# A change to a kernel

A Trainium2 kernel in Tile for eight cores. Each change is traced through the code before it is run; then its result is given, and at the end why.

## The reference

~~~python
import jax, jax.numpy as jnp
from jax import lax
import numpy as np
D_MODEL = 1024
BATCH = 1
SEQ = 512
DEPTH = 1
POOL_WINDOWS = (2, 4, 8, 16)
POOL_GROUPS = len(POOL_WINDOWS)
POOL_WIDTH = D_MODEL
POOL_GROUP = POOL_WIDTH // POOL_GROUPS
SGU_CHUNK = 128
SGU_WIDTH = D_MODEL
SGU_HEADS = 8
SGU_HEAD_DIM = SGU_WIDTH // SGU_HEADS
N_BRANCHES = 2
IN_WIDTH = POOL_WIDTH + 2 * SGU_WIDTH + N_BRANCHES * D_MODEL
D_FF = 2816
CONV_WIDTH = 3
PLE_DIM = 256
EPS = 1e-6
kernel_name = "hybrid_pool_sgu_convffn_ple"
def rmsnorm(x, g):
    xf = x.astype(jnp.float32)
    y = xf * lax.rsqrt(jnp.mean(xf * xf, axis=-1, keepdims=True) + EPS)
    return (y * g.astype(jnp.float32)).astype(x.dtype)
def pool_mixer(h, w_pool, pool_scale):
    T = h.shape[1]
    hf = h.astype(jnp.float32)
    c = jnp.cumsum(hf, axis=1)
    t = jnp.arange(T)
    outs = []
    for gi, w in enumerate(POOL_WINDOWS):
        sl = slice(gi * POOL_GROUP, (gi + 1) * POOL_GROUP)
        cg = c[..., sl]
        prev = jnp.pad(cg, ((0, 0), (w, 0), (0, 0)))[:, :T]
        cnt = jnp.minimum(t + 1, w).astype(jnp.float32)[None, :, None]
        outs.append((cg - prev) / cnt - hf[..., sl])
    pooled = jnp.stack(outs, axis=2).astype(h.dtype)
    y = jnp.einsum('btgc,gcd->btgd', pooled, w_pool)
    return y.reshape(h.shape) * pool_scale
def spatial_gating(z_uv, sgu_norm, w_spatial, b_spatial):
    B, T, _ = z_uv.shape
    z = jax.nn.gelu(z_uv, approximate=False)
    u, v = z[..., :SGU_WIDTH], z[..., SGU_WIDTH:]
    v = rmsnorm(v, sgu_norm)
    nc = T // SGU_CHUNK
    v = v.reshape(B, nc, SGU_CHUNK, SGU_HEADS, SGU_HEAD_DIM)
    mask = jnp.tril(jnp.ones((SGU_CHUNK, SGU_CHUNK), dtype=w_spatial.dtype))
    ws = w_spatial * mask[None]
    mixed = jnp.einsum('hts,bnshd->bnthd', ws, v)
    mixed = mixed + jnp.transpose(b_spatial)[None, None, :, :, None]
    return u * mixed.reshape(B, T, SGU_WIDTH)
def conv_ffn(h, w_up, conv_w, conv_b, w_down):
    T = h.shape[1]
    up = h @ w_up
    up_pad = jnp.pad(up, ((0, 0), (CONV_WIDTH - 1, 0), (0, 0)))
    conv = conv_b
    for k in range(CONV_WIDTH):
        conv = conv + conv_w[k] * up_pad[:, k:k + T]
    a, b = conv[..., :D_FF], conv[..., D_FF:]
    return (jax.nn.gelu(a, approximate=False) * b) @ w_down
def setup_float32(seed: int = 0) -> dict:
    key = jax.random.key(0)
    ks = jax.random.split(key, 24)
    f32 = jnp.float32
    L, D = DEPTH, D_MODEL
    def nrm(k, shape, scale):
        return jax.random.normal(k, shape, f32) * scale
    def gain(k, shape):
        return 1.0 + 0.05 * jax.random.normal(k, shape, f32)
    return {
        "x": nrm(ks[0], (BATCH, SEQ, D), 1.0),
        "p": nrm(ks[1], (DEPTH, BATCH, SEQ, PLE_DIM), 1.0),
        "mix_norm": gain(ks[2], (L, D)),
        "w_in": nrm(ks[3], (L, D, IN_WIDTH), D ** -0.5),
        "w_pool": nrm(ks[4], (L, POOL_GROUPS, POOL_GROUP, POOL_GROUP), POOL_GROUP ** -0.5),
        "pool_scale": gain(ks[5], (L, POOL_WIDTH)),
        "sgu_norm": gain(ks[6], (L, SGU_WIDTH)),
        "w_spatial": nrm(ks[7], (L, SGU_HEADS, SGU_CHUNK, SGU_CHUNK), 0.5 * SGU_CHUNK ** -0.5),
        "b_spatial": gain(ks[8], (L, SGU_HEADS, SGU_CHUNK)),
        "w_branch_a": nrm(ks[9], (L, POOL_WIDTH, D), POOL_WIDTH ** -0.5),
        "w_branch_b": nrm(ks[10], (L, SGU_WIDTH, D), SGU_WIDTH ** -0.5),
        "w_out": nrm(ks[11], (L, D, D), D ** -0.5),
        "ffn_norm": gain(ks[12], (L, D)),
        "w_up": nrm(ks[13], (L, D, 2 * D_FF), D ** -0.5),
        "conv_w": nrm(ks[14], (L, CONV_WIDTH, 2 * D_FF), CONV_WIDTH ** -0.5),
        "conv_b": nrm(ks[15], (L, 2 * D_FF), 0.02),
        "w_down": nrm(ks[16], (L, D_FF, D), D_FF ** -0.5),
        "ple_norm": gain(ks[17], (L, D)),
        "w_ple_gate": nrm(ks[18], (L, D, D), D ** -0.5),
        "w_ple": nrm(ks[19], (L, PLE_DIM, D), PLE_DIM ** -0.5),
        "final_norm": gain(ks[20], (D,)),
    }
def reference_float32(x, p, mix_norm, w_in, w_pool, pool_scale, sgu_norm, w_spatial, b_spatial,
              w_branch_a, w_branch_b, w_out, ffn_norm, w_up, conv_w, conv_b, w_down,
              ple_norm, w_ple_gate, w_ple, final_norm):
    o_uv = POOL_WIDTH
    o_gate = POOL_WIDTH + 2 * SGU_WIDTH
    for i in range(DEPTH):
        h = rmsnorm(x, mix_norm[i])
        z = h @ w_in[i]
        z_pool = z[..., :o_uv]
        z_uv = z[..., o_uv:o_gate]
        z_gate = z[..., o_gate:]
        y_a = pool_mixer(z_pool, w_pool[i], pool_scale[i]) @ w_branch_a[i]
        y_b = spatial_gating(z_uv, sgu_norm[i], w_spatial[i], b_spatial[i]) @ w_branch_b[i]
        gates = jax.nn.sigmoid(z_gate.astype(jnp.float32)).astype(x.dtype)
        g_a, g_b = gates[..., :D_MODEL], gates[..., D_MODEL:]
        x = x + (g_a * y_a + g_b * y_b) @ w_out[i]
        h = rmsnorm(x, ffn_norm[i])
        x = x + conv_ffn(h, w_up[i], conv_w[i], conv_b[i], w_down[i])
        gate = jax.nn.sigmoid((rmsnorm(x, ple_norm[i]) @ w_ple_gate[i]).astype(jnp.float32)).astype(x.dtype)
        x = x + gate * (p[i] @ w_ple[i])
    return rmsnorm(x, final_norm)
_drawn_inputs = setup_float32
def setup_float32(seed=0):
    import zlib
    import numpy as np
    out = dict(_drawn_inputs(seed))
    spreads = {}
    factors = {'sgu_norm': 22.593,
     'b_spatial': 3.796,
     'conv_b': 4.319,
     'ple_norm': 74.622,
     'pool_scale': 4.297,
     'ffn_norm': 3.277}
    for name, (base, spread) in spreads.items():
        noise = np.random.default_rng([zlib.crc32(name.encode()), seed]).standard_normal(out[name].shape)
        drawn = base * np.exp(spread * noise) if base else spread * noise
        out[name] = __import__('jax').numpy.asarray(drawn.astype(out[name].dtype))
    for name, factor in factors.items():
        out[name] = (out[name] * factor).astype(out[name].dtype)
    return out
def setup_inputs():
    return {k: jnp.asarray(v).astype(jnp.bfloat16) for k, v in setup_float32(0).items()}
def reference(**inputs):
    out = reference_float32(**{k: v.astype(jnp.float32) for k, v in inputs.items()})
    return jax.tree.map(lambda v: v.astype(jnp.bfloat16), out)
~~~

## The kernel

This version passes the check below.

~~~python
from contextlib import ExitStack
import numpy as np
import ml_dtypes
from concourse import mybir
import concourse.bass as bass
from concourse.libnrt import logical_to_physical_core_id, get_dma_mask_from_physical, PhysicalAddress
ALL = ("core_a", "core_b", "hbm")
def input_shard_spec():
    pair = ("core_a", "core_b")
    return {
        "x": (None, "hbm", None),
        "p": (None, None, ALL, None),
        "w_pool": (None, pair, None, None),
        "pool_scale": (None, pair),
        "sgu_norm": (None, pair),
        "w_spatial": (None, pair, None, None),
        "b_spatial": (None, pair, None),
        "w_branch_a": (None, None, "hbm"),
        "w_branch_b": (None, None, "hbm"),
        "w_out": (None, None, "hbm"),
        "w_down": (None, ALL, None),
    }
def core_tables():
    t = np.zeros((8, 128, 296), np.float32)
    for core in range(8):
        th = core % 2
        w = 2 << (core // 2)
        for n in range(2):
            for s in range(128):
                for o in range(128):
                    if 0 <= o - s < w:
                        t[core, s, n * 128 + o] = 1.0 / (min(o + 1, w) if n == 0 and th == 0 else w)
                t[core, s, n * 128 + s] -= 1.0
        for o in range(16):
            for s in range(128):
                if o + 128 - s < w:
                    t[core, s, 256 + o] = 1.0 / w
            for s in range(16):
                if th and o + 16 - s < w:
                    t[core, s, 272 + o] = 1.0 / w
        t[core, :, 288 + th::2] = 1.0
    return t.astype(ml_dtypes.bfloat16)
def kernel(tc, ins, outs):
    nc = tc.nc
    bf = mybir.dt.bfloat16
    f32 = mybir.dt.float32
    i32 = mybir.dt.int32
    AF = mybir.ActivationFunctionType
    OP = mybir.AluOpType
    AX = mybir.AxisListType
    G = [list(range(8))]
    ds = bass.ds
    EPS = 1e-6
    tab_d = nc.inline_tensor(core_tables(), name="core_tab")
    id_d = nc.inline_tensor(np.eye(128, dtype=ml_dtypes.bfloat16), name="ident_tab")
    with tc.sbuf_pool(name="sb", bufs=1) as sb, tc.psum_pool(name="ps", bufs=8) as ps, ExitStack() as stack:
        def T(shape, dt, name, tag=None, bufs=None):
            return sb.tile(shape, dt, name=name, tag=tag or name, bufs=bufs)
        def P(shape, dt, name):
            return ps.tile(shape, dt, name=name, tag="bank")
        xh = T([16, 1024], bf, "xh")
        xo = T([128, 512], bf, "xo")
        vall = T([128, 8, 2], f32, "vall")
        rab = T([128, 8, 4, 64], bf, "rab")
        grc = T([128, 8, 2, 64], bf, "grc")
        mp = [T([128, 2, 128], bf, "mp%d" % i) for i in range(2)]
        xall = [T([128, 8, 256], bf, "xall%d" % i) for i in range(2)]
        s1all = T([128, 8, 1], f32, "s1all")
        drcv = [T([128, 8, 2, 64], bf, "drcv%d" % i) for i in range(4)]
        oall = T([64, 8, 1024], bf, "oall")
        received = [xh, xo, vall, rab, grc, *mp, *xall, s1all, *drcv, oall]
        cc = stack.enter_context(tc.collective(replica_groups=G, shared_outs=[t[:] for t in received], sems=len(received)))
        sems = list(cc.sems)
        stack.enter_context(tc.manual_schedule())
        def arms():
            for arm in tc.SwitchCoreId([mybir.EngineType.Pool], n=512):
                lg = arm.logical
                def phys(rank):
                    return logical_to_physical_core_id((lg - lg % 8 + rank) % 128, arm.node_id_4, trn_type="TRN2")
                def send(out, in_, recv, to):
                    dst = phys(to)
                    mask = get_dma_mask_from_physical(arm.pa.phys, dst)
                    cc.remote_dma(out, in_, remote_sem=recv, pid=PhysicalAddress.from_phys(dst).pnc,
                                  routing_id=arm.pa.rid, dma_engine_mask=mask)
                    return bin(mask).count("1")
                total = sum(bin(get_dma_mask_from_physical(phys(q), phys(0))).count("1") for q in range(8))
                yield lg % 8, send, total
        def to_partner(out, in_):
            recv = sems.pop()
            for me, send, _ in arms():
                n = send(out, in_, recv, me ^ 1)
            return lambda: cc.wait_inc(recv, n, acquire=[out])
        def bcast(out, in_, **pattern):
            recv = sems.pop()
            inc = cc.remote_dma_broadcast_einops(out, in_, remote_sem=recv, **pattern)
            return lambda: cc.wait_inc(recv, inc, acquire=[out])
        def after(load, inst):
            tc.add_manual_dep(load.ins, inst.ins.name,
                              mybir.DependencyInfo(mybir.DependencyClass.Sync, mybir.DependencyReason.DATA),
                              reason="load order")
            return load
        xs = T([128, 2, 1024], bf, "xs")
        ident = T([128, 128], bf, "ident")
        mrow = T([8, 128], bf, "mrow")
        nc.scalar.dma_start(out=ident[:], in_=id_d[:, :])
        nc.sync.dma_start(out=xs[:, 0, :], in_=ins["x"][0, 0:128, :])
        nc.sync.dma_start(out=mrow[:], in_=ins["mix_norm"][0].rearrange("(k p) -> k p", p=128))
        nc.sync.dma_start(out=xs[:, 1, :], in_=ins["x"][0, 128:256, :])
        nc.scalar.preload_act_table(AF.Gelu)
        pid = nc.sync.partition_id()
        th = pid % 2
        tg = pid // 2
        wv = T([128, 8, 256], bf, "wv")
        wp = T([128, 8, 256], bf, "wp")
        wu = T([128, 8, 256], bf, "wu")
        wga = T([128, 8, 2, 128], bf, "wga")
        wgb = T([128, 8, 2, 128], bf, "wgb")
        w_in_v = ins["w_in"][0].rearrange("(k p) c -> p k c", p=128)
        w_gate_v = ins["w_in"][0].rearrange("(k p) (s h c) -> p k s h c", p=128, s=5, h=2)
        tab = T([128, 296], bf, "tab")
        wpool = T([128, 2, 256], bf, "wpool")
        crow = T([8, 352], bf, "crow")
        for w, off in ((wv, 2048), (wp, 0), (wu, 1024)):
            nc.sync.dma_start(out=w[:], in_=w_in_v[:, :, ds(off + tg * 256, 256)])
            if off == 2048:
                nc.sync.dma_start(out=tab[:], in_=tab_d[ds(pid, 1), :, :].rearrange("a p c -> p (a c)"))
        nc.sync.dma_start(out=crow[0:6, :], in_=ins["conv_w"][0].rearrange("k (h c) -> (k h) c", h=2)[:, ds(pid * 352, 352)])
        nc.sync.dma_start(out=crow[6:8, :], in_=ins["conv_b"][0].rearrange("(h c) -> h c", h=2)[:, ds(pid * 352, 352)])
        nc.sync.dma_start(out=wpool[:], in_=ins["w_pool"][0, 0].rearrange("(i p) c -> p i c", p=128))
        ws = T([128, 2, 128], bf, "ws")
        nc.gpsimd.dma_start(out=ws[:], in_=ins["w_spatial"][0].rearrange("h t s -> t h s"))
        bsp = T([128, 2, 128], bf, "bsp")
        nc.gpsimd.dma_start(out=bsp[:].rearrange("p h t -> p (h t)"),
                            in_=ins["b_spatial"][0].rearrange("(o h) t -> o (h t)", o=1).to_broadcast([128, 256]))
        tril = T([128, 128], bf, "tril")
        nc.gpsimd.memset(tril[:], 1.0)
        nc.gpsimd.affine_select(out=tril[:], in_=tril[:], compare_op=OP.is_ge, fill=0.0, base=0,
                                pattern=[[1, 128]], channel_multiplier=-1)
        recv = sems.pop()
        for me, send, _ in arms():
            g, a = me // 2, me % 2
            rows = xs[(g % 2) * 64:(g % 2) * 64 + 64, g // 2, :]
            n = send(xh[:], xs[112:128, 1, :], recv, me ^ 1)
            n += send(xo[a * 64:(a + 1) * 64, :], rows[:, (1 - a) * 512:(2 - a) * 512], recv, me ^ 1)
            n += send(xo[a * 64:(a + 1) * 64, :], rows[:, a * 512:(a + 1) * 512], recv, me)
        cc.wait_inc(recv, n, acquire=[xh[:], xo[:]])
        vrow = T([28, 128], bf, "vrow")
        for i, n in enumerate(("ffn_norm", "ple_norm", "final_norm")):
            src = ins[n]
            src = src[0, :] if len(src.shape) == 2 else src[:]
            nc.gpsimd.dma_start(out=vrow[i * 8:(i + 1) * 8, :], in_=src.rearrange("(k p) -> k p", p=128))
        for i, n in enumerate(("pool_scale", "sgu_norm")):
            nc.gpsimd.dma_start(out=vrow[24 + 2 * i:26 + 2 * i, :], in_=ins[n][0].rearrange("(k p) -> k p", p=128))
        ss = T([128, 2], f32, "ss")
        ssh = T([16, 1], f32, "ssh")
        ones = T([128, 128], bf, "ones")
        nc.vector.memset(ones[:], 1.0)
        onesf = T([128, 128], f32, "onesf")
        nc.vector.memset(onesf[:], 1.0)
        epst = T([128, 1], f32, "epst")
        nc.vector.memset(epst[:], EPS)
        def warm(n, w=128):
            q = P([128, 128], f32, "warm")
            for _ in range(n):
                nc.tensor.matmul(q[:, 0:w], lhsT=ones[:], rhs=ones[:, 0:w], start=True, stop=True)
        def rsqrt_steps(out, x, tag):
            sh = list(x.shape)
            a = T(sh, f32, tag + "_a")
            b = T(sh, f32, tag + "_b")
            v = nc.vector
            yield v.tensor_scalar(a[:].bitcast(i32), x[:].bitcast(i32), 1, None, op0=OP.logical_shift_right)
            yield v.tensor_scalar(out[:].bitcast(i32), a[:].bitcast(i32), -1.0, float(0x5F3759DF), op0=OP.mult, op1=OP.add)
            for _ in range(2):
                yield v.tensor_tensor(b[:], out[:], out[:], op=OP.mult)
                yield v.scalar_tensor_tensor(b[:], b[:], -0.5, x[:], op0=OP.mult, op1=OP.mult)
                yield v.scalar_tensor_tensor(out[:], b[:], 1.5, out[:], op0=OP.add, op1=OP.mult)
        def rsqrt(out, x, tag):
            for _ in rsqrt_steps(out, x, tag):
                pass
        warm(22)
        xT = T([128, 8, 272], bf, "xT")
        junk = T([128, 1024], bf, "junk")
        junk2 = T([128, 1024], bf, "junk2")
        KD = 5
        nc.vector.scalar_tensor_tensor(junk2[:], xs[:, 0, :], 1.0, xs[:, 0, :], op0=OP.mult, op1=OP.mult,
                                       accum_out=ss[:, 0:1])
        nc.scalar.activation(junk[:], xs[:, 1, :], AF.Square, accum_out=ss[:, 1:2])
        gmix = T([128, 8], f32, "gmix")
        for t in range(2):
            xp = P([128, 8, 128], bf, "xp")
            for k in range(8):
                nc.tensor.transpose(xp[:, k, :], xs[:, t, k * 128:(k + 1) * 128], ident[:])
            if t == 0:
                identf = T([128, 128], f32, "identf")
                nc.vector.tensor_copy(identf[:], ident[:])
                mps = P([128, 8], bf, "mps")
                nc.tensor.transpose(mps[:], mrow[:], ident[0:8, 0:8])
                nc.vector.tensor_copy(gmix[:], mps[:])
            nc.vector.tensor_tensor(xT[:, 0:KD, t * 128:(t + 1) * 128], xp[:, 0:KD, :],
                                    gmix[:, 0:KD].unsqueeze(2).to_broadcast([128, KD, 128]), op=OP.mult)
            for k in range(KD, 8):
                nc.scalar.activation(xT[:, k, t * 128:(t + 1) * 128], xp[:, k, :], AF.Copy, scale=gmix[:, k:k + 1])
        ms = T([128, 2], f32, "ms")
        nc.vector.tensor_scalar(ms[:], ss[:], 1.0 / 1024, EPS, op0=OP.mult, op1=OP.add)
        r = T([128, 2], f32, "r")
        rsqrt(r, ms, "r")
        def ztok(w, nm):
            q = [P([128, 256], f32, nm + str(t)) for t in range(2)]
            for t in range(2):
                for k in range(8):
                    nc.tensor.matmul(q[t][:], lhsT=xT[:, k, t * 128:(t + 1) * 128], rhs=w[:, k, :],
                                     start=(k == 0), stop=(k == 7))
            return q
        vg = T([128, 2, 256], bf, "vg")
        vss = T([128, 2], f32, "vss")
        dg = T([128, 4, 128], f32, "dg")
        vq = ztok(wv, "vq")
        for t in range(2):
            nc.vector.tensor_scalar(dg[:, t, :], identf[:], r[:, t:t + 1], None, op0=OP.mult)
        for t in range(2):
            gel = nc.scalar.activation(vg[:, t, :], vq[t][:], AF.Gelu, scale=r[:, t:t + 1])
            nc.vector.scalar_tensor_tensor(junk2[:, 0:256], vg[:, t, :], 1.0, vg[:, t, :], op0=OP.mult, op1=OP.mult,
                                           accum_out=vss[:, t:t + 1])
        vsnd = T([128, 8, 2], f32, "vsnd")
        nc.vector.tensor_tensor(vsnd[:], vss[:].unsqueeze(1).to_broadcast([128, 8, 2]),
                                tab[:, 288:296].unsqueeze(2).to_broadcast([128, 8, 2]), op=OP.mult)
        got_v = bcast(vall[:], vsnd[:], rearrange="R p S f -> S p R f")
        got_v()
        for i, w in enumerate((wga, wgb)):
            for h in range(2):
                ld = nc.sync.dma_start(out=w[:, :, h], in_=w_gate_v[:, :, 3 + i, h, ds(tg * 128, 128)])
                if i == h == 0:
                    after(ld, gel)
        w_ba = T([128, 8, 512], bf, "w_ba")
        w_bb = T([128, 8, 512], bf, "w_bb")
        def load_branch(n, w):
            v = ins[n][0].rearrange("(k p) c -> p k c", p=128)
            return [nc.sync.dma_start(out=w[:, h * 4:h * 4 + 4, :], in_=v[:, h * 4:h * 4 + 4, :]) for h in range(2)]
        load_branch("w_branch_a", w_ba)
        rbq = P([128, 256], f32, "rbq")
        for t in range(2):
            nc.tensor.matmul(rbq[:, t * 128:(t + 1) * 128], lhsT=onesf[:], rhs=dg[:, t, :], start=True, stop=True)
        rb = T([128, 256], f32, "rb")
        nc.scalar.activation(rb[:], rbq[:], AF.Copy)
        nc.scalar.activation(junk[0:16, :], xh[:], AF.Square, accum_out=ssh[:])
        def zc(w, nm, between=None):
            q = P([128, 2, 256], f32, nm)
            for j in range(2):
                for k in range(8):
                    nc.tensor.matmul(q[:, j, :], lhsT=w[:, k, j], rhs=xT[:, k, 0:256], start=(k == 0), stop=(k == 7))
                if j == 0 and between:
                    between()
            return q
        def scaled(q, nm):
            z = T([128, 2, 256], f32, nm + "_s", tag="zc", bufs=2)
            last = nc.vector.tensor_tensor(z[:], q[:], rb[:].unsqueeze(1).to_broadcast([128, 2, 256]), op=OP.mult)
            return z, last
        hp = P([128, 8, 16], bf, "hp")
        for k in range(8):
            nc.tensor.transpose(hp[:, k, :], xh[:, k * 128:(k + 1) * 128], ident[0:16, 0:16])
        nc.vector.tensor_tensor(xT[:, :, 256:272], hp[:], gmix[:].unsqueeze(2).to_broadcast([128, 8, 16]), op=OP.mult)
        zq = ztok(wp, "zq")
        uq = zc(wu[:].rearrange("p k (j c) -> p k j c", j=2), "uq")
        zhq = P([16, 256], f32, "zhq")
        for k in range(8):
            nc.tensor.matmul(zhq[:], lhsT=xT[:, k, 256:272], rhs=wp[:, k, :], start=(k == 0), stop=(k == 7))
        wsp = P([128, 2, 128], bf, "wsp")
        wsT = T([128, 2, 128], bf, "wsT")
        for j in range(2):
            nc.tensor.transpose(wsp[:, j, :], ws[:, j, :], ident[:])
        zpool = T([128, 2, 256], bf, "zpool")
        u = T([128, 2, 256], bf, "u")
        nc.vector.tensor_tensor(wsT[:], wsp[:], tril[:].unsqueeze(1).to_broadcast([128, 2, 128]), op=OP.mult)
        vsum = T([128, 2], f32, "vsum")
        msh = T([16, 1], f32, "msh")
        rv = T([128, 2], f32, "rv")
        rh = T([16, 1], f32, "rh")
        nc.vector.tensor_reduce(vsum[:], vall[:].rearrange("p r f -> p f r"), axis=AX.X, op=OP.add)
        nc.vector.tensor_scalar(msh[:], ssh[:], 1.0 / 1024, EPS, op0=OP.mult, op1=OP.add)
        nc.vector.tensor_scalar(vsum[:], vsum[:], 1.0 / 1024, EPS, op0=OP.mult, op1=OP.add)
        for i, _ in enumerate(zip(rsqrt_steps(rv, vsum, "rv"), rsqrt_steps(rh, msh, "rh"))):
            if i in (1, 4):
                nc.vector.tensor_scalar(zpool[:, i // 4, :], zq[i // 4][:], r[:, i // 4:i // 4 + 1], None, op0=OP.mult)
        vn = T([128, 2, 256], bf, "vn")
        for t in range(2):
            nc.vector.tensor_scalar(vn[:, t, :], vg[:, t, :], rv[:, t:t + 1], None, op0=OP.mult)
        uz, _ = scaled(uq, "uz")
        nc.scalar.activation(u[:], uz[:], AF.Gelu)
        sab = T([128, 8, 4, 64], bf, "sab")
        sabv = sab[:].rearrange("p (g h) x i -> p h x g i", h=2)
        mx = P([128, 2, 256], f32, "mx")
        for j in range(2):
            for n in range(2):
                nc.tensor.matmul(mx[:, j, n * 128:(n + 1) * 128], lhsT=vn[:, n, j * 128:(j + 1) * 128], rhs=wsT[:, j, :],
                                 start=True, stop=True)
        vps = P([128, 28], bf, "vps")
        nc.tensor.transpose(vps[:], vrow[:], ident[0:28, 0:28])
        vcol = T([128, 28], f32, "vcol")
        nc.scalar.activation(vcol[:], vps[:], AF.Copy)
        gffn, gple, gfin = (vcol[:, i * 8:i * 8 + 8] for i in range(3))
        zh = T([16, 256], bf, "zh")
        nc.vector.tensor_scalar(zh[:], zhq[:], rh[:, 0:1], None, op0=OP.mult)
        mxs = T([128, 2, 256], f32, "mxs")
        for j in range(2):
            nc.vector.scalar_tensor_tensor(
                mxs[:, j, :].rearrange("p (n t) -> p n t", n=2), mx[:, j, :].rearrange("p (n t) -> p n t", n=2),
                vcol[:, 26 + j:27 + j], bsp[:, j, :].unsqueeze(1).to_broadcast([128, 2, 128]), op0=OP.mult, op1=OP.add)
        nc.vector.tensor_tensor(sabv[:, 0, 2:4], mxs[:].rearrange("p j (g i) -> p j g i", i=64),
                                u[:].rearrange("p j (g i) -> p j g i", i=64), op=OP.mult)
        pT = P([128, 2, 256], f32, "pT")
        pTs = T([128, 2, 256], bf, "pTs")
        for j in range(2):
            c = slice(j * 128, (j + 1) * 128)
            nc.tensor.matmul(pT[:, j, 0:128], lhsT=zpool[:, 0, c], rhs=tab[:, 0:128], start=True, stop=False)
            nc.tensor.matmul(pT[:, j, 0:16], lhsT=zh[:, c], rhs=tab[0:16, 272:288], start=False, stop=True)
            nc.tensor.matmul(pT[:, j, 128:256], lhsT=zpool[:, 1, c], rhs=tab[:, 128:256], start=True, stop=False)
            nc.tensor.matmul(pT[:, j, 128:144], lhsT=zpool[:, 0, c], rhs=tab[:, 256:272], start=False, stop=True)
        nc.scalar.activation(pTs[:], pT[:], AF.Copy)
        gout = T([128, 8, 2, 64], bf, "gout")
        goutv = gout[:].rearrange("p (g h) k i -> p k h g i", h=2)
        aq = P([128, 2, 256], f32, "aq")
        def pool_mm():
            for j in range(2):
                for i in range(2):
                    nc.tensor.matmul(aq[:, j, :], lhsT=wpool[:, i, j * 128:(j + 1) * 128], rhs=pTs[:, i, :],
                                     start=(i == 0), stop=(i == 1))
        gaq = zc(wga, "gaq", pool_mm)
        aev = [nc.scalar.activation(sabv[:, 0, j], aq[:, j, :].rearrange("p (g i) -> p g i", i=64), AF.Copy,
                                    scale=vcol[:, 24 + j:25 + j]) for j in range(2)]
        nc.vector.tensor_copy(sabv[:, 1], sabv[:, 0])
        after(load_branch("w_branch_b", w_bb)[0], aev[1])
        bcast(rab[:], sab[:], rearrange="R p S x i -> S p R x i")()
        gaz, _ = scaled(gaq, "gaz")
        nc.scalar.activation(goutv[:, 0], gaz[:].rearrange("p h (g i) -> p h g i", i=64), AF.Tanh, scale=0.5)
        gbq = zc(wgb, "gbq")
        gbz, _ = scaled(gbq, "gbz")
        gb_done = nc.scalar.activation(goutv[:, 1], gbz[:].rearrange("p h (g i) -> p h g i", i=64), AF.Tanh, scale=0.5)
        bcast(grc[:], gout[:], rearrange="R p S k i -> S p R k i")()
        w_o = T([128, 8, 512], bf, "w_o")
        for i, h in enumerate((th, 1 - th)):
            ld = nc.sync.dma_start(out=w_o[:, i * 4:i * 4 + 4, :],
                                   in_=ins["w_out"][0, ds(h * 512, 512), :].rearrange("(k p) c -> p k c", p=128))
            if i == 0:
                after(ld, gb_done)
        xop = P([128, 4, 128], bf, "xop")
        for k in range(4):
            nc.tensor.transpose(xop[:, k, :], xo[:, k * 128:(k + 1) * 128], ident[:])
        xoT = T([128, 4, 128], bf, "xoT")
        nc.vector.tensor_copy(xoT[:], xop[:])
        rabv = rab[:].rearrange("p (q a) x i -> p q x a i", a=2)
        def branch(w, br, nm):
            q = P([128, 4, 128], f32, nm)
            for kh in range(2):
                for n in range(4):
                    for k in range(kh * 4, kh * 4 + 4):
                        nc.tensor.matmul(q[:, n, :], lhsT=w[:, k, n * 128:(n + 1) * 128],
                                         rhs=rabv[:, k // 2, br * 2 + k % 2], start=(kh == n == k == 0), stop=(n == 3 and k == 7))
            return q
        cps = P([128, 3, 8], bf, "cps")
        for j in range(3):
            n = 128 if j < 2 else 96
            nc.tensor.transpose(cps[0:n, j, :], crow[:, j * 128:j * 128 + n], ident[0:8, 0:8])
        cv = T([128, 3, 8], f32, "cv")
        nc.scalar.activation(cv[:, 0:2, :], cps[:, 0:2, :], AF.Copy)
        nc.scalar.activation(cv[0:96, 2, :], cps[0:96, 2, :], AF.Copy)
        dgc = T([96, 2, 3, 96], bf, "dgc")
        for s in range(2):
            for tap in range(3):
                nc.scalar.activation(dgc[:, s, tap, :], ident[0:96, 0:96], AF.Copy,
                                     scale=cv[0:96, 2, 2 * tap + s:2 * tap + s + 1])
        gk = grc[:].rearrange("p (q a) k i -> p q k a i", a=2)
        def v4(x):
            return x.rearrange("p q (a i) -> p q a i", a=2)
        w_up = T([128, 2, 2, 2, 2, 352], bf, "w_up")
        upv = ins["w_up"][0].rearrange("(h i j p) (s c) -> p i h j s c", p=128, h=2, i=2, s=2)
        def load_up(i, h, gate=None):
            for j in range(2):
                ld = nc.sync.dma_start(out=w_up[:, i, h, j], in_=upv[:, i, h, j, :, ds(pid * 352, 352)])
                if j == 0 and gate is not None:
                    after(ld, gate)
        def fold_norm(i, h, j, eng):
            k = h * 4 + i * 2 + j
            if eng is nc.scalar:
                eng.activation(w_up[:, i, h, j], w_up[:, i, h, j], AF.Copy, scale=gffn[:, k:k + 1])
            else:
                eng.tensor_scalar(w_up[:, i, h, j], w_up[:, i, h, j], gffn[:, k:k + 1], None, op0=OP.mult)
        load_up(0, 0)
        load_up(0, 1)
        ya = branch(w_ba, 0, "ya")
        yb = branch(w_bb, 1, "yb")
        ma = T([128, 4, 128], f32, "ma")
        nc.vector.scalar_tensor_tensor(v4(ma[:]), gk[:, :, 0], 1.0, v4(ya[:]), op0=OP.add, op1=OP.mult)
        mb = T([128, 4, 128], f32, "mb")
        mo = [T([128, 2, 128], bf, "mo%d" % i) for i in range(2)]
        for i in range(2):
            s = slice(2 * i, 2 * i + 2)
            nc.vector.scalar_tensor_tensor(v4(mb[:, s, :]), gk[:, s, 1], 1.0, v4(yb[:, s, :]), op0=OP.add, op1=OP.mult)
            mo_done = nc.vector.tensor_tensor(mo[i][:], ma[:, s, :], mb[:, s, :], op=OP.add)
            to_partner(mp[i][:], mo[i][:])()
        load_up(1, 0, mo_done)
        oq = [P([128, 2, 128], f32, "oq%d" % i) for i in range(2)]
        x1 = [T([128, 2, 128], bf, "x1_%d" % i) for i in range(2)]
        sq1 = T([128, 4, 128], bf, "sq1")
        def out_mm(i, ks):
            for k in ks:
                src = (mo if k < 4 else mp)[(k % 4) // 2]
                for n in range(2):
                    c = (i * 2 + n) * 128
                    nc.tensor.matmul(oq[i][:, n, :], lhsT=w_o[:, k, c:c + 128], rhs=src[:, k % 2, :],
                                     start=(k == n == 0), stop=(n == 1 and k == 7))
        for i in range(2):
            out_mm(i, range(4))
        for h in range(2):
            for j in range(2):
                fold_norm(0, h, j, nc.scalar)
        for i in range(2):
            out_mm(i, range(4, 8))
            x1i = nc.vector.scalar_tensor_tensor(x1[i][:], oq[i][:], 0.5, xoT[:, 2 * i:2 * i + 2, :], op0=OP.mult, op1=OP.add)
            nc.scalar.activation(sq1[:, 2 * i:2 * i + 2, :], x1[i][:], AF.Square)
            bcast(xall[i][:], x1[i][:].rearrange("p j t -> p (j t)"), repeat="R p f -> S p R f")()
            if i:
                load_up(1, 1, x1i)
        st1 = P([128, 1], f32, "st1")
        for k in range(4):
            nc.tensor.matmul(st1[:], lhsT=sq1[:, k, :], rhs=ones[:, 0:1], start=(k == 0), stop=(k == 3))
        s1 = T([128, 1], f32, "s1")
        nc.vector.tensor_scalar(s1[:], st1[:], 1.0 / 1024, EPS / 2, op0=OP.mult, op1=OP.add)
        bcast(s1all[:], s1[:], repeat="R p f -> S p R f")()
        pm = T([64, 256], bf, "pm")
        nc.sync.dma_start(out=pm[:], in_=ins["p"][0, 0])
        w_dn = T([128, 3, 1024], bf, "w_dn")
        nc.sync.dma_start(out=w_dn[:, 0:2, :], in_=ins["w_down"][0, 0:256, :].rearrange("(k p) c -> p k c", p=128))
        nc.sync.dma_start(out=w_dn[0:96, 2, :], in_=ins["w_down"][0, 256:352, :])
        xres = T([128, 8, 64], bf, "xres")
        for i in range(2):
            for h in range(2):
                nc.sync.dma_start(
                    out=xres[:, h * 4 + i * 2:h * 4 + i * 2 + 2, :],
                    in_=xall[i][:, ds((pid % 4) * 2 + h, 1), :].rearrange("p o (j t) -> p (o j) t", j=2)[:, :, ds((pid // 4) * 64, 64)])
        w_ple = T([128, 2, 1024], bf, "w_ple")
        nc.sync.dma_start(out=w_ple[:], in_=ins["w_ple"][0].rearrange("(k p) c -> p k c", p=128))
        w_g = T([128, 8, 1024], bf, "w_g")
        gv = ins["w_ple_gate"][0].rearrange("(k p) c -> p k c", p=128)
        for h in range(2):
            nc.sync.dma_start(out=w_g[:, :, h * 512:(h + 1) * 512], in_=gv[:, :, h * 512:(h + 1) * 512])
        for h in range(2):
            fold_norm(1, h, 0, nc.scalar)
            fold_norm(1, h, 1, nc.vector)
        def up_mm(q, j, s, i):
            n = 128 if j < 2 else 96
            for h in range(2):
                for jj in range(2):
                    nc.tensor.matmul(q[0:n].rearrange("p (a g i) -> p a g i", a=2, g=4),
                                     lhsT=w_up[:, i, h, jj, s, j * 128:j * 128 + n],
                                     rhs=xall[i][:].rearrange("p (g h) (j a i) -> p h j a g i", h=2, j=2, a=2)[:, h, jj],
                                     start=(i == h == jj == 0), stop=(i == h == jj == 1))
        uq = {(j, s): P([128, 512], f32, "uq%d%d" % (j, s)) for j in range(2) for s in range(2)}
        warm(20)
        for s in range(2):
            up_mm(uq[0, s], 0, s, 0)
        for s in range(2):
            up_mm(uq[0, s], 0, s, 1)
        for s in range(2):
            up_mm(uq[1, s], 1, s, 0)
        ms1 = T([128, 4], f32, "ms1")
        sv = s1all[:].rearrange("p (g h) f -> p g (h f)", h=2)
        nc.vector.tensor_tensor(ms1[:], sv[:, :, 0], sv[:, :, 1], op=OP.add)
        r1 = T([128, 4], f32, "r1")
        rsqrt(r1, ms1, "r1")
        nc.vector.tensor_tensor(dg[:], identf[:].unsqueeze(1).to_broadcast([128, 4, 128]),
                                r1[:].unsqueeze(2).to_broadcast([128, 4, 128]), op=OP.mult)
        r1q = P([128, 2, 4, 64], f32, "r1q")
        for g in range(4):
            nc.tensor.matmul(r1q[:, :, g, :], lhsT=onesf[:], rhs=dg[:, g, :], start=True, stop=True)
        r1b = T([128, 512], f32, "r1b")
        nc.scalar.activation(r1b[:], r1q[:].rearrange("p a g i -> p (a g i)"), AF.Copy)
        fT = T([128, 3, 512], bf, "fT")
        tiles = [(j, s) for j in range(3) for s in range(2)]
        ups, cs, gs = {}, {}, {}
        def rows(i):
            return 128 if tiles[i][0] < 2 else 96
        def scale_up(i, q):
            n = rows(i)
            ups[i] = sb.tile([128, 512], f32, name="up", bufs=3)
            nc.vector.tensor_tensor(ups[i][0:n], q[0:n], r1b[0:n], op=OP.mult)
        def tap2(i):
            n, (j, s) = rows(i), tiles[i]
            cs[i] = sb.tile([128, 512], f32, name="c", bufs=3)
            nc.scalar.activation(cs[i][0:n], ups[i][0:n], AF.Identity, scale=cv[0:n, j, 4 + s:5 + s], bias=cv[0:n, j, 6 + s:7 + s])
        def taps(i):
            n, (j, s) = rows(i), tiles[i]
            for tap, d in ((2, 1), (0, 2)):
                nc.vector.scalar_tensor_tensor(cs[i][0:n, d:], ups[i][0:n, 0:512 - d], cv[0:n, j, tap + s:tap + s + 1],
                                               cs[i][0:n, d:], op0=OP.mult, op1=OP.add)
        upb = T([128, 2, 514], bf, "upb")
        nc.vector.memset(upb[:, :, 0:2], 0.0)
        def diag_taps(s):
            q = P([128, 512], f32, "cq%d" % s)
            for tap in range(3):
                nc.tensor.matmul(q[0:96], lhsT=dgc[:, s, tap, :], rhs=upb[0:96, s, tap:tap + 512],
                                 start=(tap == 0), stop=(tap == 2))
            return q
        def gelu(i):
            gs[i] = sb.tile([128, 512], f32, name="g", bufs=2)
            nc.scalar.activation(gs[i][0:rows(i)], cs[i][0:rows(i)], AF.Gelu)
        def product(i, eng):
            n, j = rows(i), tiles[i][0]
            eng.tensor_tensor(fT[0:n, j, :], gs[i - 1][0:n], cs[i][0:n], op=OP.mult)
        for i in (2, 3):
            up_mm(uq[tiles[i]], *tiles[i], 1)
        for i in (4, 5):
            uq[tiles[i]] = P([128, 512], f32, "uq%d" % i)
            up_mm(uq[tiles[i]], *tiles[i], 0)
            up_mm(uq[tiles[i]], *tiles[i], 1)
        for i in range(4):
            scale_up(i, uq[tiles[i]])
            tap2(i)
            if i:
                taps(i - 1)
                if i % 2:
                    gelu(i - 1)
                else:
                    product(i - 1, nc.gpsimd)
        nc.vector.tensor_tensor(upb[0:96, 0, 2:], uq[2, 0][0:96], r1b[0:96], op=OP.mult)
        taps(3)
        product(3, nc.gpsimd)
        nc.vector.tensor_tensor(upb[0:96, 1, 2:], uq[2, 1][0:96], r1b[0:96], op=OP.mult)
        ca = diag_taps(0)
        gs[4] = sb.tile([128, 512], f32, name="g", bufs=2)
        nc.scalar.activation(gs[4][0:96], ca[0:96], AF.Gelu, bias=cv[0:96, 2, 6:7])
        ppp = P([128, 2, 64], bf, "ppp")
        for k in range(2):
            nc.tensor.transpose(ppp[:, k, :], pm[:, k * 128:(k + 1) * 128], ident[0:64, 0:64])
        ppT = T([128, 2, 64], bf, "ppT")
        nc.scalar.activation(ppT[:], ppp[:], AF.Copy)
        plq = P([128, 8, 64], f32, "plq")
        for n in range(8):
            for k in range(2):
                nc.tensor.matmul(plq[:, n, :], lhsT=w_ple[:, k, n * 128:(n + 1) * 128], rhs=ppT[:, k, :],
                                 start=(k == 0), stop=(k == 1))
        tail = T([128, 4, 8, 64], f32, "tail", tag="w_bb")
        pl, gz, gt, x3 = (tail[:, i] for i in range(4))
        nc.scalar.activation(pl[:], plq[:], AF.Copy, scale=0.5)
        def bc(g, i=0, n=8):
            return g[:, i:i + n].unsqueeze(2).to_broadcast([128, n, 64])
        HV = (slice(0, 4), slice(4, 8))
        dsnds = T([128, 4, 8, 2, 64], bf, "dsnd", tag="w_ba")
        sq2 = T([128, 8, 64], bf, "sq2")
        h3 = T([128, 8, 64], bf, "h3")
        dq = {}
        def down(c, js):
            for j in js:
                n = 128 if j < 2 else 96
                nc.tensor.matmul(dq[c][:], lhsT=w_dn[0:n, j, c * 128:(c + 1) * 128], rhs=fT[0:n, j, :],
                                 start=(j == 0), stop=(j == 2))
        ND = 5
        for c in range(ND):
            dq[c] = P([128, 512], f32, "dn")
            down(c, (0, 1))
            if c == 1:
                cb = diag_taps(1)
                nc.vector.scalar_tensor_tensor(fT[0:96, 2, :], cb[0:96], cv[0:96, 2, 7:8], gs[4][0:96], op0=OP.add, op1=OP.mult)
        for c in range(8):
            if c >= ND:
                dq[c] = P([128, 512], f32, "dn")
            down(c, (2,) if c < ND else (0, 1, 2))
            src = dq[c][:].rearrange("p (s t) -> p s t", s=8)
            if c % 2:
                nc.vector.tensor_copy(dsnds[:, c // 2, :, c % 2, :], src)
                bcast(drcv[c // 2][:], dsnds[:, c // 2], rearrange="R p S c t -> S p R c t")()
            else:
                nc.scalar.activation(dsnds[:, c // 2, :, c % 2, :], src, AF.Copy)
        nc.scalar.preload_act_table(AF.Sqrt)
        x2 = [P([128, 2, 64], f32, "x2_%d" % i) for i in range(4)]
        gq = [P([128, 4, 64], f32, "gq%d" % i) for i in range(2)]
        st2 = P([128, 64], f32, "st2")
        def gate_mm(ks):
            for n in range(8):
                for k in ks:
                    nc.tensor.matmul(gq[n // 4][:, n % 4, :], lhsT=w_g[:, k, n * 128:(n + 1) * 128], rhs=h3[:, k, :],
                                     start=(n % 4 == k == 0), stop=(n % 4 == 3 and k == 7))
        for i in range(4):
            c = slice(2 * i, 2 * i + 2)
            nc.tensor.matmul(x2[i][:], lhsT=ident[:], rhs=xres[:, c, :], start=True, stop=False)
            for rr in range(8):
                nc.tensor.matmul(x2[i][:], lhsT=ident[:], rhs=drcv[i][:, rr], start=False, stop=(rr == 7))
            nc.vector.tensor_tensor(h3[:, c, :], x2[i][:], bc(gple, 2 * i, 2), op=OP.mult)
            nc.scalar.activation(sq2[:, c, :], x2[i][:], AF.Square)
            if i == 2:
                gate_mm(range(2))
        gate_mm(range(2, 6))
        gate_mm((6, 7))
        for k in range(8):
            nc.tensor.matmul(st2[:], lhsT=ones[:], rhs=sq2[:, k, :], start=(k == 0), stop=(k == 7))
        sd2 = T([128, 64], f32, "sd2")
        nc.scalar.activation(sd2[:], st2[:], AF.Sqrt, scale=1.0 / 1024, bias=epst[:])
        nc.scalar.preload_act_table(AF.Tanh)
        rs2 = T([128, 64], f32, "rs2")
        nc.vector.reciprocal(rs2[:], sd2[:])
        x3g = T([128, 8, 64], bf, "x3g")
        sq3 = T([128, 8, 64], bf, "sq3")
        for i in range(2):
            nc.vector.tensor_tensor(gz[:, HV[i], :], gq[i][:], rs2[:].unsqueeze(1).to_broadcast([128, 4, 64]), op=OP.mult)
            nc.scalar.activation(gt[:, HV[i], :], gz[:, HV[i], :], AF.Tanh, scale=0.5)
        nc.scalar.preload_act_table(AF.Sqrt)
        for i in range(2):
            nc.vector.scalar_tensor_tensor(x3[:, HV[i], :], gt[:, HV[i], :], 1.0, pl[:, HV[i], :], op0=OP.add, op1=OP.mult)
            for c in (2 * i, 2 * i + 1):
                cs_ = slice(2 * c, 2 * c + 2)
                nc.vector.tensor_tensor(x3[:, cs_, :], x3[:, cs_, :], x2[c][:], op=OP.add)
            nc.scalar.activation(sq3[:, HV[i], :], x3[:, HV[i], :], AF.Square)
            nc.gpsimd.tensor_tensor(x3g[:, HV[i], :], x3[:, HV[i], :], bc(gfin, 4 * i, 4), op=OP.mult)
        st3 = P([64, 1], f32, "st3")
        for k in range(8):
            nc.tensor.matmul(st3[:], lhsT=sq3[:, k, :], rhs=ones[:, 0:1], start=(k == 0), stop=(k == 7))
        sd3 = T([64, 1], f32, "sd3")
        nc.scalar.activation(sd3[:], st3[:], AF.Sqrt, scale=1.0 / 1024, bias=epst[0:64])
        rs3 = T([64, 1], f32, "rs3")
        nc.vector.reciprocal(rs3[:], sd3[:])
        os_ = T([64, 1024], bf, "os_")
        ops = []
        for i in range(2):
            q = P([64, 4, 128], bf, "op%d" % i)
            for k in range(4):
                nc.tensor.transpose(q[:, k, :], x3g[:, i * 4 + k, :], ident[:])
            ops.append(q[:].rearrange("p k c -> p (k c)"))
        nc.vector.tensor_scalar(os_[:, 0:512], ops[0], rs3[:, 0:1], None, op0=OP.mult)
        nc.scalar.activation(os_[:, 512:1024], ops[1], AF.Copy, scale=rs3[:, 0:1])
        recv = sems.pop()
        for me, send, total in arms():
            send(oall[:, me, :], os_[:], recv, 0)
            if me == 0:
                cc.wait_inc(recv, total, acquire=[oall[:]])
        with tc.If(pid == 0):
            nc.sync.dma_start(out=outs[0][0].rearrange("(r p) c -> p r c", p=64), in_=oall[:])
~~~

## The check

Each version is built for the chip and then run in the instruction-level simulator with its race detector on. The run must end, and the outputs must be finite and agree with the reference within bounds. A version can fail by a data race, a semaphore race, a deadlock, NaN or inf, wrong values, a read of memory that it has not written, or a refusal by the build. The simulator fills memory that was never written with NaN and refuses most reads of bytes that still belong to an earlier tile. Tile gives a tile its slot at its first write; tiles of one tag take their slots in the order in which the code first writes them, while other ready work may be reordered; a deadlock over slots is found when the kernel is built.

## Change 1, to the kernel above

~~~diff
--- before.py
+++ after.py
@@ -219,13 +219,14 @@
             nc.vector.tensor_scalar(dg[:, t, :], identf[:], r[:, t:t + 1], None, op0=OP.mult)
         for t in range(2):
             gel = nc.scalar.activation(vg[:, t, :], vq[t][:], AF.Gelu, scale=r[:, t:t + 1])
-            nc.vector.scalar_tensor_tensor(junk2[:, 0:256], vg[:, t, :], 1.0, vg[:, t, :], op0=OP.mult, op1=OP.mult,
+            nc.vector.scalar_tensor_tensor(junk2[:, t * 256:t * 256 + 256], vg[:, t, :], 1.0, vg[:, t, :], op0=OP.mult, op1=OP.mult,
                                            accum_out=vss[:, t:t + 1])
         vsnd = T([128, 8, 2], f32, "vsnd")
         nc.vector.tensor_tensor(vsnd[:], vss[:].unsqueeze(1).to_broadcast([128, 8, 2]),
                                 tab[:, 288:296].unsqueeze(2).to_broadcast([128, 8, 2]), op=OP.mult)
         got_v = bcast(vall[:], vsnd[:], rearrange="R p S f -> S p R f")
         got_v()
+        nc.gpsimd.memset(oall[:], 0.0)
         for i, w in enumerate((wga, wgb)):
             for h in range(2):
                 ld = nc.sync.dma_start(out=w[:, :, h], in_=w_gate_v[:, :, 3 + i, h, ds(tg * 128, 128)])
@@ -259,18 +260,18 @@
         for k in range(8):
             nc.tensor.transpose(hp[:, k, :], xh[:, k * 128:(k + 1) * 128], ident[0:16, 0:16])
         nc.vector.tensor_tensor(xT[:, :, 256:272], hp[:], gmix[:].unsqueeze(2).to_broadcast([128, 8, 16]), op=OP.mult)
-        zq = ztok(wp, "zq")
-        uq = zc(wu[:].rearrange("p k (j c) -> p k j c", j=2), "uq")
-        zhq = P([16, 256], f32, "zhq")
-        for k in range(8):
-            nc.tensor.matmul(zhq[:], lhsT=xT[:, k, 256:272], rhs=wp[:, k, :], start=(k == 0), stop=(k == 7))
         wsp = P([128, 2, 128], bf, "wsp")
         wsT = T([128, 2, 128], bf, "wsT")
         for j in range(2):
             nc.tensor.transpose(wsp[:, j, :], ws[:, j, :], ident[:])
+        nc.vector.tensor_tensor(wsT[:], wsp[:], tril[:].unsqueeze(1).to_broadcast([128, 2, 128]), op=OP.mult)
+        zq = ztok(wp, "zq")
+        zhq = P([16, 256], f32, "zhq")
+        for k in range(8):
+            nc.tensor.matmul(zhq[:], lhsT=xT[:, k, 256:272], rhs=wp[:, k, :], start=(k == 0), stop=(k == 7))
+        uq = zc(wu[:].rearrange("p k (j c) -> p k j c", j=2), "uq")
         zpool = T([128, 2, 256], bf, "zpool")
         u = T([128, 2, 256], bf, "u")
-        nc.vector.tensor_tensor(wsT[:], wsp[:], tril[:].unsqueeze(1).to_broadcast([128, 2, 128]), op=OP.mult)
         vsum = T([128, 2], f32, "vsum")
         msh = T([16, 1], f32, "msh")
         rv = T([128, 2], f32, "rv")
@@ -384,8 +385,6 @@
                 eng.activation(w_up[:, i, h, j], w_up[:, i, h, j], AF.Copy, scale=gffn[:, k:k + 1])
             else:
                 eng.tensor_scalar(w_up[:, i, h, j], w_up[:, i, h, j], gffn[:, k:k + 1], None, op0=OP.mult)
-        load_up(0, 0)
-        load_up(0, 1)
         ya = branch(w_ba, 0, "ya")
         yb = branch(w_bb, 1, "yb")
         ma = T([128, 4, 128], f32, "ma")
@@ -394,10 +393,11 @@
         mo = [T([128, 2, 128], bf, "mo%d" % i) for i in range(2)]
         for i in range(2):
             s = slice(2 * i, 2 * i + 2)
-            nc.vector.scalar_tensor_tensor(v4(mb[:, s, :]), gk[:, s, 1], 1.0, v4(yb[:, s, :]), op0=OP.add, op1=OP.mult)
-            mo_done = nc.vector.tensor_tensor(mo[i][:], ma[:, s, :], mb[:, s, :], op=OP.add)
+            mb_done = nc.vector.scalar_tensor_tensor(v4(mb[:, s, :]), gk[:, s, 1], 1.0, v4(yb[:, s, :]), op0=OP.add, op1=OP.mult)
+            nc.vector.tensor_tensor(mo[i][:], ma[:, s, :], mb[:, s, :], op=OP.add)
             to_partner(mp[i][:], mo[i][:])()
-        load_up(1, 0, mo_done)
+        load_up(0, 0, mb_done)
+        load_up(0, 1)
         oq = [P([128, 2, 128], f32, "oq%d" % i) for i in range(2)]
         x1 = [T([128, 2, 128], bf, "x1_%d" % i) for i in range(2)]
         sq1 = T([128, 4, 128], bf, "sq1")
@@ -418,8 +418,7 @@
             x1i = nc.vector.scalar_tensor_tensor(x1[i][:], oq[i][:], 0.5, xoT[:, 2 * i:2 * i + 2, :], op0=OP.mult, op1=OP.add)
             nc.scalar.activation(sq1[:, 2 * i:2 * i + 2, :], x1[i][:], AF.Square)
             bcast(xall[i][:], x1[i][:].rearrange("p j t -> p (j t)"), repeat="R p f -> S p R f")()
-            if i:
-                load_up(1, 1, x1i)
+            load_up(1, i, x1i)
         st1 = P([128, 1], f32, "st1")
         for k in range(4):
             nc.tensor.matmul(st1[:], lhsT=sq1[:, k, :], rhs=ones[:, 0:1], start=(k == 0), stop=(k == 3))
@@ -445,7 +444,6 @@
             nc.sync.dma_start(out=w_g[:, :, h * 512:(h + 1) * 512], in_=gv[:, :, h * 512:(h + 1) * 512])
         for h in range(2):
             fold_norm(1, h, 0, nc.scalar)
-            fold_norm(1, h, 1, nc.vector)
         def up_mm(q, j, s, i):
             n = 128 if j < 2 else 96
             for h in range(2):
@@ -455,13 +453,10 @@
                                      rhs=xall[i][:].rearrange("p (g h) (j a i) -> p h j a g i", h=2, j=2, a=2)[:, h, jj],
                                      start=(i == h == jj == 0), stop=(i == h == jj == 1))
         uq = {(j, s): P([128, 512], f32, "uq%d%d" % (j, s)) for j in range(2) for s in range(2)}
-        warm(20)
-        for s in range(2):
-            up_mm(uq[0, s], 0, s, 0)
-        for s in range(2):
-            up_mm(uq[0, s], 0, s, 1)
-        for s in range(2):
-            up_mm(uq[1, s], 1, s, 0)
+        warm(8)
+        for i in range(2):
+            for s in range(2):
+                up_mm(uq[i, s], i, s, 0)
         ms1 = T([128, 4], f32, "ms1")
         sv = s1all[:].rearrange("p (g h) f -> p g (h f)", h=2)
         nc.vector.tensor_tensor(ms1[:], sv[:, :, 0], sv[:, :, 1], op=OP.add)
@@ -469,6 +464,10 @@
         rsqrt(r1, ms1, "r1")
         nc.vector.tensor_tensor(dg[:], identf[:].unsqueeze(1).to_broadcast([128, 4, 128]),
                                 r1[:].unsqueeze(2).to_broadcast([128, 4, 128]), op=OP.mult)
+        for h in range(2):
+            fold_norm(1, h, 1, nc.vector)
+        for s in range(2):
+            up_mm(uq[0, s], 0, s, 1)
         r1q = P([128, 2, 4, 64], f32, "r1q")
         for g in range(4):
             nc.tensor.matmul(r1q[:, :, g, :], lhsT=onesf[:], rhs=dg[:, g, :], start=True, stop=True)
@@ -589,9 +588,9 @@
             if i == 2:
                 gate_mm(range(2))
         gate_mm(range(2, 6))
-        gate_mm((6, 7))
         for k in range(8):
             nc.tensor.matmul(st2[:], lhsT=ones[:], rhs=sq2[:, k, :], start=(k == 0), stop=(k == 7))
+        gate_mm((6, 7))
         sd2 = T([128, 64], f32, "sd2")
         nc.scalar.activation(sd2[:], st2[:], AF.Sqrt, scale=1.0 / 1024, bias=epst[:])
         nc.scalar.preload_act_table(AF.Tanh)
@@ -631,5 +630,4 @@
             send(oall[:, me, :], os_[:], recv, 0)
             if me == 0:
                 cc.wait_inc(recv, total, acquire=[oall[:]])
-        with tc.If(pid == 0):
-            nc.sync.dma_start(out=outs[0][0].rearrange("(r p) c -> p r c", p=64), in_=oall[:])
+        nc.sync.dma_start(out=outs[0][0].rearrange("(r p) c -> p r c", p=64), in_=oall[:])
~~~

### Trace

1. Hunks in diff order.
   - `junk2[:, 0:256]` becomes `junk2[:, t * 256:t * 256 + 256]`.
   - `nc.gpsimd.memset(oall[:], 0.0)` is added after `got_v()`.
   - The `wsp` transposes and the `wsT` multiply move ahead of `zq`, and `zhq` moves ahead of `uq` (PSUM tag `bank`).
   - `load_up(0, 0)` and `load_up(0, 1)` move behind the branches, gated by `mb_done`. `load_up(1, i, x1i)` replaces the two old loads.
   - `fold_norm(1, h, 1, nc.vector)` moves behind `dg`. `warm(20)` becomes `warm(8)`, and the `up_mm` calls are reordered.
   - `gate_mm((6, 7))` moves behind the `st2` matmuls.
   - `tc.If(pid == 0)` is dropped from the output DMA.

2. `junk2` is [128, 1024]. With t=0 the columns are 0:256, and with t=1 they are 256:512. Both are in bounds, the contents are never read, and the two halves no longer overlap. This closes.

3. Memset operand: `oall` is [64, 8, 1024] bf16 in SBUF, 16 KiB per partition, already allocated. GpSimd may write SBUF, and the fill has no PSUM operand. Legal.

4. Can the memset on core 0 collide with a remote write into `oall`, erasing a row? Rank q executes `send(oall[:, me, :], os_[:], recv, 0)` only after its `os_`, which needs `x2`, hence `drcv` from every rank, core 0 included. Core 0 sends `dsnds` only after `down`, which reads `fT`. `fT[0:n, 0, :]` and `fT[0:n, 1, :]` are written by `product(..., nc.gpsimd)`, later Pool instructions than the memset. The Trainium skill gives GpSimd a strict FIFO per Q7 core but warns that consecutive Pool instructions are no barrier between cores, so issue order alone proves little. The PE, however, waits on completion of the Pool product. An instruction completes only when all eight cores are done, and each core takes the memset before its share of the product. So the memset has landed before `down` runs, before the broadcast, and before any rank can build `os_`. Rank 0's own send is later still. The remote writes are ordered behind the fill.

5. Does the unconditional output DMA read unwritten bytes? On ranks 1 to 7 nothing arrives in `oall`, but the memset writes all 64×8×1024 elements locally, and Tile tracks that write for the Sync DMA. Those ranks store zeros. On rank 0 the arm runs `cc.wait_inc(recv, total, acquire=[oall[:]])`, with `total` summing the masks of all 8 senders, and the DMA follows that acquire. The read is covered on every rank.

6. Does writing `outs` from eight cores break the result? `outs[0]` is this core's output argument. The old code wrote it on core 0 alone and passed, so the result taken is core 0's. Were it one tensor common to all cores, seven zero writers would race. How `outs` is placed is not printed. The inputs are sharded per core and the program runs per core, which points to separate tensors. A residual doubt stays.

7. Bank order in the early section is now: warm, xp0, mps, xp1, vq0, vq1, rbq, hp, wsp, zq0, zq1, zhq, uq, mx, vps, pT, aq, gaq, gbq. Can a slot cycle form? With eight slots, in the strictest rotation wsp needs warm, zq0 needs xp0, zhq needs xp1, uq needs vq0 (read by Gelu), mx needs vq1, vps needs rbq (read by the `rb` activation), pT needs hp, aq needs wsp (read by `wsT`, now early), and gaq needs zq0 (read by `zpool`). Every reader stands earlier in its own queue than anything depending on the new tile. `wsT` needs `ws` and `tril`, both produced on Pool before the first arms. No cycle.

8. `wsT` is written before `mx` reads it. `zh` reads `zhq`, and `uz` reads `uq`; both are complete before those reads. The swap changes no value.

9. Could the gated `load_up` block Sync for ever? Sync holds `w_up[:, 0]` until the last `mb`, which needs `yb` and `grc`, hence `w_bb` and `wgb`, all queued earlier on Sync. `w_o` also precedes it. Next, `load_up(1, 0, x1i)` waits for `x1[0]`, which needs `oq[0]`: `w_o`, `mo`, `mp`. The Scalar queue runs `fold_norm(0, ...)` before the first Square, needing only the `mb_done` loads. `load_up(1, 1)` waits for `x1[1]`, which needs no `w_up`. `xres`, `pm` and the rest follow. No wait points backwards.

10. Coverage of `w_up`: (0,0), (0,1), (1,0) and (1,1) are each loaded once with j=0,1. Folds: (0,h,0/1) on Scalar, (1,h,0) on Scalar, (1,h,1) on Vector. The Vector folds now stand after `dg` and before the first `up_mm(uq[0, s], 0, s, 1)`, whose jj=1 matmuls read them. Each of eight blocks is scaled once before its first read.

11. `up_mm(uq[i, s], i, s, 0)` with i=0,1 gives j=0 then j=1 for K half 0: the same four groups opened as before, each in its own bank. The second halves come for j=0 here and for j=1 in `for i in (2, 3)`. Start occurs once, on i==h==jj==0. By the skill's rule on `first_mm`, which clears a whole bank, no other group shares these banks, so sums survive. First-write order stays warm, uq00, uq01, uq10, uq11, r1q. `r1q` now follows the second-half matmuls, which wait for Vector folds standing after `dg`; those need only `s1all` and loads. No cycle.

12. `st2` between the gate parts has its own bank. First writes remain gq0, gq1, x2_3, st2. `gq` keeps its single start per bank, `gz` reads after k=7, and `sd2` after all k of `st2`.

13. Forecast: no certain fault is met. The riskiest new access is the memset of `oall` on core 0 against remote writes, closed by the PE's wait on `product(..., nc.gpsimd)` feeding `down`. The placement of `outs` leaves a smaller doubt. A pass is expected.

Verdict before the run: it passes the check (chance of passing: 79 in 100).

### Result

The version passed the check.

## Why change 1 passed

A near version gave wrong values:

~~~text
AssertionError: relative error 2.688846e-01 > 2e-2
assert 0.268884593403629 < 0.02
~~~

From that version to this one:

~~~diff
--- before.py
+++ after.py
@@ -458,6 +458,4 @@
             for s in range(2):
                 up_mm(uq[i, s], i, s, 0)
-        for s in range(2):
-            up_mm(uq[0, s], 0, s, 1)
         ms1 = T([128, 4], f32, "ms1")
         sv = s1all[:].rearrange("p (g h) f -> p g (h f)", h=2)
@@ -469,4 +467,6 @@
         for h in range(2):
             fold_norm(1, h, 1, nc.vector)
+        for s in range(2):
+            up_mm(uq[0, s], 0, s, 1)
         r1q = P([128, 2, 4, 64], f32, "r1q")
         for g in range(4):
~~~

The easiest place to break was the reordered half-1 work: `up_mm(uq[0, s], 0, s, 1)` reads `w_up[:, 1, h, jj, ...]` for jj=0 and 1, and the jj=1 blocks are multiplied by `gffn` in place by `fold_norm(1, h, 1, nc.vector)`, which this change moved behind `dg`. In this version both `up_mm` calls are written after that loop, so the tracked write-then-read dependency makes the matmuls wait for the scaled weights.

The near version has the two calls before `ms1`, ahead of the Vector folds. There the matmuls are recorded as readers of the raw loaded blocks and the fold becomes a later overwrite that waits for them. Everything is ordered, so no race is reported, but the j=0 tiles of both s miss the `ffn_norm` gain (scaled by 3.277) on two of eight k blocks, k=3 and k=7. The message, relative error 2.688846e-01 against 2e-2, fits that. The rule comes from the code and Tile's tracking: dependencies follow written order, so a read placed before an in-place update gets the old value.

The dropped `tc.If` holds because `nc.gpsimd.memset(oall[:], 0.0)` writes all of `oall` locally before the now unconditional DMA reads it on every core.

On a chip. No chip run of this version is shown, and a pass in the simulator leaves that open.

The trace in hindsight. The forecast was right. Step 10 decided it: it placed the Vector folds "before the first `up_mm(uq[0, s], 0, s, 1)`, whose jj=1 matmuls read them", exactly the order the near version breaks. Step 4's chain from the memset through the Pool product to `down` agrees with the code. Step 5 speaks of rank 0's `cc.wait_inc` as an acquire that the DMA follows; that call executes nothing itself, but the DMA reads `oall`, which is in `acquire=`, and after the join waits for the largest announced count, so the conclusion stands. Step 6 rested on the unprinted placement of `outs`; the pass settles that doubt for the check. Step 7 misorders two tiles. `zc(wga, "gaq", pool_mm)` runs the j=0 matmuls into `gaq` before `pool_mm` first writes `aq`, so the first-write order is pT, gaq, aq, gbq. In the strict rotation `gaq` therefore takes the bank of `wsp`, and `aq` takes that of `zq0`. Both of those are read earlier, by `wsT` and `zpool`, so the finding of no cycle stands.

To carry over. When an in-place scaling of weights is moved later in a Tile kernel, check that every matmul reading those blocks is written after it; a read written earlier is ordered cleanly and uses unscaled values without any race report.
